# A change to a kernel

A Trainium2 kernel in raw Bass. Each change is traced through the code before it is run; then its result is given, and at the end why.

## The inputs

From the reference program:

~~~python
D_MODEL = 1024
BATCH = 1
SEQ = 512
DEPTH = 2
N_MIXERS = 2
CONV_CHANNELS = D_MODEL
CONV_WIDTH = 31
HEAD_DIM = 64
HEADS_PER_GROUP = 4
DILATION_PAIRS = ((128, 1), (512, 4), (2048, 16))
N_GROUPS = len(DILATION_PAIRS)
N_HEADS = N_GROUPS * HEADS_PER_GROUP
D_ATTN = N_HEADS * HEAD_DIM
N_BUCKETS = 32
REL_MAX_DISTANCE = 2048
D_FF = -(-8 * D_MODEL // (3 * 256)) * 256
EPS = 1e-6
N_CONV_LAYERS = (DEPTH + 1) // 2
N_ATTN_LAYERS = DEPTH // 2
NEG_INF = -1e30
DEPTH_2 = 1
RET_HEADS = 8
DSA_HEADS = 8
RET_WIDTH = RET_HEADS * HEAD_DIM
DSA_WIDTH = DSA_HEADS * HEAD_DIM
MIX_WIDTH = RET_WIDTH + DSA_WIDTH
IDX_HEADS = 8
IDX_DIM = 64
TOPK_MAX = 256
RET_CHUNK = 128
Q_BLOCK = 128
D_FF_2 = 2816
CONV_WIDTH_2 = 3
ROPE_THETA = 10000.0
IN_SIZES = (RET_WIDTH, RET_WIDTH, RET_WIDTH, RET_WIDTH,
            DSA_WIDTH, HEAD_DIM, HEAD_DIM,
            IDX_HEADS * IDX_DIM, IDX_DIM, IDX_HEADS)
_drawn_inputs = setup_inputs
def setup_inputs(seed=0):
    out = dict(first_inputs(seed))
    for name, value in second_inputs(seed + 1).items():
        if name != "x":
            out[name + "_2"] = value
    return out
def setup_inputs(seed=0):
    import zlib
    import numpy as np
    out = dict(_drawn_inputs(seed))
    spreads = {}
    factors = {'conv_b_pw1': 2.685,
     'conv_ln_b': 3.103,
     'mix_norm_post_2': 3.507,
     'ffn_norm_pre_2': 3.483,
     'ffn_norm_post_2': 5.084,
     'conv_b_2': 7.058}
    for name, (base, spread) in spreads.items():
        noise = np.random.default_rng([zlib.crc32(name.encode()), seed]).standard_normal(out[name].shape)
        drawn = base * np.exp(spread * noise) if base else spread * noise
        out[name] = __import__('jax').numpy.asarray(drawn.astype(out[name].dtype))
    for name, factor in factors.items():
        out[name] = (out[name] * factor).astype(out[name].dtype)
    return out
~~~

## The kernel

This version passes the check below. Parts that the changes do not touch are left out, as marked.

~~~python
import concourse.bass as bass
from concourse import mybir
from concourse.alu_op_type import AluOpType as ALU
from contextlib import ExitStack
F32 = mybir.dt.float32
F32R = mybir.dt.float32r
ACT = mybir.ActivationFunctionType
AX = mybir.AxisListType
P = 128
SEQ = 512
D_MODEL = 1024
DT = D_MODEL // P
CONV_WIDTH = 31
FF_TILES = 22
FF_HALF = FF_TILES // 2
# ... lines 16 to 21 left out
          ("qkv", 9, 8), ("wo", 4, 6),
          ("gu1a", 11, 8), ("dn1a", 4, 11), ("gu1b", 11, 8), ("dn1b", 4, 11),
          ("inp", 13, 8), ("wout", 4, 8),
          ("gu2a", 11, 8), ("dn2a", 4, 11), ("gu2b", 11, 8), ("dn2b", 4, 11)]
VECS = [("norm_mix0", 8), ("norm_mix1", 8), ("norm_ffn0", 8), ("norm_ffn1", 8), ("final", 8),
        ("b_pw1", 16), ("w_dw", CONV_WIDTH * 8), ("b_dw", 8), ("ln_g", 8), ("ln_b", 8), ("b_pw2", 8),
        ("mix_pre", 8), ("mix_post", 8), ("ffn_pre", 8), ("ffn_post", 8), ("conv3_w", 3 * 44), ("conv3_b", 44), ("masks", 8)]
MIX0, FFN0, MIX1, FFN1, FINAL, MIX_POST, FFN_PRE, FFN_POST = range(8)
X_BASE = {FFN0: 0, MIX1: 8, FFN1: 16, FINAL: 24, FFN_PRE: 40}
H_BASE = {MIX0: 0, FFN0: 8, MIX1: 16, FFN1: 24, FINAL: 32, FFN_PRE: 40}
Y_BASE = {MIX_POST: 0, FFN_POST: 8}
SS_ADDS = [4, 7, 7, 7, 7, 5, 7, 5]
POOL_LAST = 2
LN_PAIR = 4
LN_SUMS = [m for m in range(DT) if m != LN_PAIR + 1]
TOKEN_NORMS = [MIX0, MIX_POST, FFN_PRE, FFN_POST]
COPIED_NORMS = [FFN_PRE, FFN_POST]
SS_BASE = [sum(SS_ADDS[:n]) for n in range(8)]
HALF_TOKENS = SEQ // 2
HD = 64
GROUP_HEADS = 4
BUCKETS = 32
NEG = -1e30
DIAG = 384
TOPK = 128
RET_HEADS = 8
# ... lines 48 to 65 stand in the diff
    for t in range(6):
        if 2 * t < GROUP_HEADS:
            jobs.append((t, [(0, 0, 128, [0]), (1, 128, 256, [0, 1])]))
            jobs.append((t, [(2, 0, 256, [1, 2]), (3, 256, 256, [2, 3])]))
        else:
            jobs.append((t, [(b, 128 * b, 128, [b]) for b in range(4)]))
    return jobs
QKV_UNITS = [("q", 0), ("k", 0), ("v", 0), ("q", 1), ("k", 1), ("q", 2), ("k", 2), ("v", 1), ("v", 2)]
QKV_BANKS = [0, 2] + [0] * 7
QKV_TILES = {"v": 0, "q": 6, "k": 12}
SCORES_AT = [34, 46, 58, 70, 82, 94, 114, 121]
EXP_AT = [39, 51, 63, 75, 87, 99, 118, 125]
TURN_AT = [44, 56, 68, 80, 92, 104, 124, 131]
VALUES_AT = [52, 60, 72, 84, 126, 134, 141]
VT_AT = [42, 50, 122, 129, 137]
PAIR_AT = {61: 0, 85: 1, 128: 2, 136: 3}
ROWS_AT = {1: 108, 2: 132}
FACTORS_AT = 133
SPREAD_AT = [136, 137, 139, 141]
PT_TILES = [(0, 1), (2, 3), (0, 1), (2, 3), (6, 7), (4, 5), (0, 1), (2, 3)]
DSA_JOBS = [(b, t) for b in range(4) for t in range(4)]
RET_JOBS = [(t, mb) for t in range(RET_HEADS // 2) for mb in range(4)]
INP_KINDS = ["kv", "iq", "iq", "aq", "aq", "rk", "rq", "rv", "rk", "rq", "rv", "rg", "rg"]
INP_BANKS = [(2, 3), (0, 1), (6, 7)] + [(0, 1)] * 9 + [(0, 3)]
ROPE_UNITS = [j for j, k in enumerate(INP_KINDS) if k in ("iq", "rq", "rk", "aq")]
RAW_UNITS = [0] + ROPE_UNITS
# ... lines 92 to 103 left out
class Layer:
    def __init__(self, name, n, kt, base):
        self.name, self.n, self.kt, self.base = name, n, kt, base
# ... lines 107 to 134 left out
def build(nc, a, out):
    layers, base = {}, 0
    for name, n, kt in LAYERS:
        layers[name] = Layer(name, n, kt, base)
        base += n
    units = base
# ... lines 141 to 147 left out
    with ctx:
# ... lines 149 to 186 left out
        PADDED = SEQ + CONV_WIDTH - 1 + 2
        U = sb("U", [P, DT, PADDED], at=arena)
        CV = sb("CV", [P, DT, SEQ], at=arena + 2 * FF_HALF * SEQ * 4)
# ... lines 190 to 206 left out
        onehot = sb("onehot", [BUCKETS + 1, 3, DIAG], at=h_at)
        table = sb("table", [BUCKETS + 1, 12], at=h_at + 4608)
# ... lines 209 to 240 left out
        CV2 = sb("CV2", [P, SEQ], at=arena + 32256 + 2048 * 5)
# ... lines 242 to 249 left out
        tap_hi = sb("tap_hi", [P, CONV_WIDTH * DT], F32R, at=arena + 68352)
        tap_lo = sb("tap_lo", [P, CONV_WIDTH * DT], F32R, at=arena + 69344)
# ... lines 252 to 256 left out
        PS = [ctx.enter_context(nc.psum_tensor(f"PS{i}", [P, SEQ], F32)) for i in range(8)]
        AUX = PS[4:8]
# ... lines 259 to 304 left out
        acc_ready = sem("acc_ready")
# ... lines 306 to 318 left out
        pool_tap = sem("pool_tap")
# ... lines 320 to 327 left out
        pads_set = sem("pads_set")
        xn_made = sem("xn_made")
        conv_step = sem("conv_step")
        conv_made = sem("conv_made")
        ln_sum = sem("ln_sum")
# ... lines 333 to 443 left out
        gu_base = {f"gu{l}{h}": 22 * l + 11 * k for l in range(3) for k, h in enumerate("ab")}
        @block.sync
        def _(sp):
            def load(L, src, j):
                u = j.plus(L.base)
# ... lines 449 to 453 left out
            def swap_kv():
                for i, dst in enumerate((KK, II)):
# ... lines 456 to 484 left out
            for k, L in enumerate(order):
# ... lines 486 to 529 left out
        def _(pe):
            def after(made, base):
                return lambda k: (made, base + k + 1)
# ... lines 533 to 540 left out
            def products(b, kt, half, x_hi, x_lo, between=None):
# ... lines 542 to 545 left out
                last.then_inc(acc_ready, 1)
                if between is not None:
                    between()
            def both_halves(b, kt, x_hi, x_lo, ready):
                for k in range(kt):
                    pe.wait_ge(*ready(k))
                    for half in range(2):
                        last = product(b, kt, half, k, x_hi, x_lo)
                        if k == kt - 1:
                            last.then_inc(acc_ready, 1)
            def unit(L, j, x_hi, x_lo, ready=None, between=None, beside_second=None):
                u = j.plus(L.base)
# ... lines 558 to 565 left out
            def rms_sum(n):
# ... lines 567 to 569 left out
                nc.tensor.matmul(AUX[0][:], ones, SSUM[:], start=True, stop=True).then_inc(stat_ready, 1)
            def token_sum(n):
                pe.wait_ge(std_made, n)
                for part in range(3):
# ... lines 574 to 578 left out
                    for b in range(4):
                        last = nc.tensor.matmul(AUX[0][:, b:b + 1], tokens(src, b), ones[:, 0:1],
# ... lines 581 to 585 left out
            def first_sum():
                for k in range(DT // 2):
                    pe.wait_ge(ss_made, k + 1)
                    for b in range(4):
                        last = nc.tensor.matmul(AUX[0][:, b:b + 1], tokens(FIRST_SQ[2 * k], b), ones[:, 0:1],
# ... lines 591 to 610 left out
            def last_unit(L):
                u = L.base + L.n - 1
                pe.wait_ge(w_lo, u + 1)
                pe.wait_ge(acc_free, u - 1)
                for q in range(2):
                    if q:
                        pe.wait_ge(acc_free, u)
                    for half in range(2):
# ... lines 619 to 629 left out
                        last.then_inc(acc_ready, 1)
            def last_sum(q):
                pe.wait_ge(std_made, FFN_POST + q)
                for x in range(3):
# ... lines 634 to 638 left out
                    for b in (2 * q, 2 * q + 1):
                        last = nc.tensor.matmul(AUX[3 * q][:, b:b + 1], tokens(src, b), ones[:, 0:1],
                                                start=(x == 0 and b == 2 * q), stop=(x == 2 and b == 2 * q + 1))
                last.then_inc(stat_ready, 1)
            def last_spread(q):
                pe.wait_ge(r_made, FFN_POST + 1 + q)
                for bank in (AUX[1], AUX[2]):
# ... lines 646 to 648 left out
            def bias_products():
                pe.wait_ge(tab_in, 32)
                pe.wait_ge(pads_set, 2)
                pe.wait_ge(const2_in, 16)
                pe.wait_ge(acc_free, layers["pw2"].base)
                for g in range(3):
                    nc.tensor.matmul(PS[1 + g][0:GROUP_HEADS, 0:DIAG], table[:, GROUP_HEADS * g:GROUP_HEADS * (g + 1)],
                                     onehot[:, g, :], start=True, stop=True).then_inc(fvec_ps, 1)
            def conv_tap(n):
                m, t = PE_TAPS[n]
# ... lines 659 to 662 left out
                if n in (0, *PE_ENDS):
# ... lines 664 to 668 left out
                nc.tensor.matmul(AUX[p % 2][:], d_hi, x_hi, start=n in (0, *PE_ENDS), stop=False)
                nc.tensor.matmul(AUX[p % 2][:], d_hi, x_lo, start=False, stop=False)
                nc.tensor.matmul(AUX[p % 2][:], d_lo, x_hi, start=False, stop=t == CONV_WIDTH - 1).then_inc(conv_pe, 1)
            L = layers["pw1"]
            pe.wait_ge(eps_set, 3)
            zero_products(4)
            pe.wait_ge(const_in, 16)
            first_sum()
            zero_products(1)
            pe.wait_ge(r_made, MIX0 + 1)
            token_spread(AUX[1], r_ps)
            zero_products(3)
            for k in range(L.kt):
                if k == 0:
                    pe.wait_ge(first_lo, 1)
                if k == DT // 2:
                    pe.wait_ge(w_lo, 1)
                pe.wait_ge(h_lo_made, k + 1)
                for half in range(2):
                    last = product(0, L.kt, half, k, H_hi, H_lo)
                    if k == L.kt - 1:
                        last.then_inc(acc_ready, 1)
            for j in range(1, L.n):
                pe.wait_ge(w_lo, j + 1)
                if j >= 2:
                    pe.wait_ge(acc_free, j - 1)
                for half in range(2):
                    for k in range(L.kt):
                        last = product(j % 2, L.kt, half, k, H_hi, H_lo)
                        if k == L.kt - 1:
# ... lines 699 to 705 stand in the diff
            nc.tensor.matmul(PS[0][:], ones, SSUM[:], start=True, stop=False)
            for m in MEAN_PE:
# ... lines 708 to 714 stand in the diff
            last.then_inc(ln_sum_ready, 1)
            pe.wait_ge(fvec_made, 3)
            for n, m in enumerate(LN_SUMS):
                if m == LN_PAIR:
                    pe.wait_ge(xc_made, DT + 1)
                else:
                    pe.wait_ge(xc_sq, m + 1)
                nc.tensor.matmul(PS[1][:], ones, LN_SQ[m % 4], start=(n == 0), stop=(n == len(LN_SUMS) - 1)).then_inc(ln_var_ready, 1)
            pe.wait_ge(const2_in, 16)
            idle_products(PS[2], 7)
            linear("pw2", HID_hi, HID_lo, ready=after(ln_lo_made, 0))
            def three_units(L):
                pe.wait_ge(w_lo, L.base + 2)
                pe.wait_ge(acc_free, L.base)
                for k in range(L.kt + 1):
                    if k < L.kt:
                        pe.wait_ge(h_lo_made, H_BASE[FFN_PRE] + k + 1)
                        for half in range(2):
                            last = product(L.base % 2, L.kt, half, k, H_hi, H_lo)
                            if k == L.kt - 1:
                                last.then_inc(acc_ready, 1)
                    if k:
                        last = product(1 - L.base % 2, L.kt, 0, k - 1, H_hi, H_lo)
                        if k == L.kt:
                            last.then_inc(acc_ready, 1)
                for k in range(L.kt):
                    last = product(1 - L.base % 2, L.kt, 1, k, H_hi, H_lo)
                    if k == L.kt - 1:
                        last.then_inc(acc_ready, 1)
                    if k == 3:
                        pe.wait_ge(ss_made, SS_BASE[FFN_PRE] + SS_ADDS[FFN_PRE])
                        pe.wait_ge(std_made, FFN_PRE)
                        for b in range(4):
                            tok = nc.tensor.matmul(AUX[0][:, b:b + 1], tokens(SSUM, b), ones[:, 0:1], start=(b == 0), stop=(b == 3))
                        tok.then_inc(stat_ready, 1)
                pe.wait_ge(w_lo, L.base + 3)
                for half in range(2):
                    for k in range(L.kt):
                        last = product(L.base % 2, L.kt, half, k, H_hi, H_lo, 6 + half)
                        if k == L.kt - 1:
                            last.then_inc(acc_ready, 1)
                        if half == 0 and k == 2:
                            pe.wait_ge(r_made, FFN_PRE + 1)
                            token_spread(AUX[1], r_ps)
# ... lines 759 to 773 left out
            def value_transposes(t):
# ... lines 775 to 777 left out
                elif t:
# ... lines 779 to 796 left out
            def chunks(n):
                return [(blk, c + P * i, key) for blk, c, w, keys in JOBS[n][1] for i, key in enumerate(keys)]
            def dilated_transposes(n):
                if n == 0:
                    pe.wait_ge(std_made, MIX1 + 1)
                for i in range(2):
# ... lines 803 to 805 left out
                    for x, (blk, c, key) in enumerate(chunks(n)):
                        last = nc.tensor.transpose(T_BANK[i][:, x * P:(x + 1) * P], LE[:, 2 * (n % 2) + i, c:c + P], ident)
                    last.then_inc(pt_ps, 1)
            def dilated_values(n):
# ... lines 810 to 815 left out
                for x, (blk, c, key) in enumerate(ch):
                    first = x == 0 or ch[x - 1][0] != blk
                    end = x + 1 == len(ch) or ch[x + 1][0] != blk
                    for i in range(2):
                        lo = HD * i
                        last = nc.tensor.matmul(PV_BANK[lo:lo + HD, blk * P:(blk + 1) * P], VT[:, t, key, lo:lo + HD],
                                                PT1[PT_TILES[n][i]][:, x * P:(x + 1) * P], start=first, stop=end)
# ... lines 823 to 858 left out
            for j in range(1, L.n):
                u = L.base + j
# ... lines 861 to 863 left out
                for half in range(2):
                    if j >= 2:
                        pe.wait_ge(qkv_made, (0 if j == 2 else 2 * (j - 1)) + half + 1)
                    for k in range(L.kt):
                        last = product(u % 2, L.kt, half, k, H_hi, H_lo, QKV_BANKS[j] + half)
                        if k == L.kt - 1:
                            last.then_inc(acc_ready, 1)
                        beside_qkv(SLOTS * j + 8 * half + k)
            L = layers["wo"]
            pe.wait_ge(w_lo, L.base + 1)
            pe.wait_ge(l_made, 16)
            for k in range(L.kt):
# ... lines 876 to 883 left out
                for half in range(2):
                    last = product(L.base % 2, L.kt, half, k, HID_hi, HID_lo)
                    if k == L.kt - 1:
                        last.then_inc(acc_ready, 1)
# ... lines 888 to 891 left out
            def kv_transposes():
                pe.wait_ge(std_made, FINAL + 1)
                for i in range(2):
                    pe.wait_ge(inp_taken, i + 1)
                    for b in range(4):
                        last = nc.tensor.transpose(AUX[i][:, b * P:(b + 1) * P], A2[i][:, b * P:(b + 1) * P], ident)
                    last.then_inc(kv_tr, 1)
            def index_scores(p):
# ... lines 900 to 906 left out
                for i in range(2):
                    lo, w = HD * i, P * (b + 1)
                    nc.tensor.matmul(AUX[(2 * p + i) % 4][:, 0:w], IQ[lo:lo + HD, t, b * P:(b + 1) * P],
# ... lines 910 to 922 left out
            def dsa_transposes(n, i):
# ... lines 924 to 927 left out
                elif n:
# ... lines 929 to 973 left out
            def beside(g):
                if g == STAT_AT:
                    pe.wait_ge(ssum2, 8)
                    nc.tensor.matmul(AUX[1][:], ones, SSUM2[:], start=True, stop=True).then_inc(stat2_ready, 1)
# ... lines 978 to 1005 left out
            for j in range(1, L.n):
                u = L.base + j
# ... lines 1008 to 1010 left out
                for half in range(2):
# ... lines 1012 to 1017 left out
                    for k in range(L.kt):
                        last = product(u % 2, L.kt, half, k, H_hi, H_lo, INP_BANKS[j][half])
                        if k == L.kt - 1:
                            last.then_inc(acc_ready, 1)
                        beside(SLOTS * j + 8 * half + k)
            L = layers["wout"]
            pe.wait_ge(w_lo, L.base + 1)
            pe.wait_ge(inp_taken, 25)
            for k in (4, 5, 6, 7, 0, 1, 2, 3):
# ... lines 1027 to 1030 left out
                for half in range(2):
                    last = product(L.base % 2, L.kt, half, k, H_hi, H_lo, first=4, last=3)
                    if k == 3:
                        last.then_inc(acc_ready, 1)
            steps(pe, L.n, lambda j: None if j.i is None and j.c == 0 else unit(L, j, H_hi, H_lo), first=1)
            u = L.base + L.n - 1
# ... lines 1037 to 1040 left out
            token_spread(AUX[1], r_ps)
# ... lines 1042 to 1046 left out
        def split_hi(act, L, j):
            u = j.plus(L.base + 2)
# ... lines 1049 to 1052 left out
        def hi_of(act, u, kt):
# ... lines 1054 to 1056 left out
            if u.i is not None or u.c >= 2:
                act.wait_ge(acc_ready, u.v(2, -2))
            nc.scalar.activation(W_hi[b][:, 0:n], W_raw[b][:, 0:n], ACT.Copy).then_inc(w_hi, 1)
        @block.scalar
        def _(act):
# ... lines 1062 to 1098 left out
            def token_std(n):
                act.wait_ge(stat_ready, n + 1)
                nc.scalar.activation(STD4[:], AUX[0][:, 0:4], ACT.Sqrt, bias=epst[:], scale=1.0 / D_MODEL).then_inc(std_made, 1)
            def std(n):
                act.wait_ge(stat_ready, n + 1)
                nc.scalar.activation(STD[:], AUX[0][:], ACT.Sqrt, bias=epst[:], scale=1.0 / D_MODEL).then_inc(std_made, 1)
            def first_square(m):
                nc.scalar.activation(FIRST_SQ[m], X[:, m, :], ACT.Square).then_inc(sq_made, 1)
            def normed_hi(m):
                act.wait_ge(xn_made, m + 1)
                nc.scalar.activation(H_hi[:, m, :], CV[:, m, :], ACT.Copy, scale=vec("norm_mix0", m)).then_inc(h_hi_made, 1)
            warm_table(ACT.Sqrt)
            for m in range(DT):
                if m % 2 == 0:
                    act.wait_ge(x_in[m // 2], 16)
                first_square(m)
            token_std(MIX0)
            act.wait_ge(first_in, 16)
            nc.scalar.activation(W_hi[0][:, 0:FIRST_COLS], W_raw[0][:, 0:FIRST_COLS], ACT.Copy).then_inc(w_half, 1)
            act.wait_ge(gain_in, 16)
            for m in range(DT):
                if m == 3:
                    act.wait_ge(raw_in[0], 16)
                    nc.scalar.activation(W_hi[0][:, FIRST_COLS:2 * FIRST_COLS], W_raw[0][:, FIRST_COLS:2 * FIRST_COLS],
                                         ACT.Copy).then_inc(w_hi, 1)
                normed_hi(m)
                if m == 5:
                    hi_of(act, At(1), kts[1])
            act.wait_ge(vec_in, 16)
            act.dma_start(cmat[:, 2:9, :], a["cmat"][:, 2:9, :]).then_inc(const2_in, 16)
            nc.scalar.activation(tap_hi[:], vecs[:, vec_at["w_dw"]:vec_at["w_dw"] + CONV_WIDTH * DT], ACT.Copy).then_inc(w_parts, 1)
            L = layers["pw1"]
            act.wait_ge(eps_set, 2)
            def take_conv():
                act.wait_ge(conv_pe, PE_ENDS[0])
                m = PE_TILES[0][0]
                nc.scalar.activation(CV[:, m, :], AUX[0][:], ACT.Identity, bias=vec("b_dw", m)).then_inc(conv_pe_taken, 1)
# ... lines 1136 to 1142 stand in the diff
                nc.scalar.activation(TAP[k % len(TAP)], U[:, m, t:t + SEQ], ACT.Copy,
                                     scale=vec("w_dw", t * DT + m)).then_inc(act_scaled, 1)
            def conv_hi(p):
                m = PE_TILES[p][0]
                act.wait_ge(glu_made, m + 1)
                if p >= 2:
                    act.wait_ge(conv_pe, PE_ENDS[p - 2])
                n = SEQ + CONV_WIDTH - 1
                nc.scalar.activation(UP_hi[:, p % 2, 0:n], U[:, m, 0:n], ACT.Copy).then_inc(u_hi, 1)
            def diagonals(c):
                if c == 0:
                    act.wait_ge(w_parts, 2)
                if c >= CHUNK_BUFS:
                    act.wait_ge(conv_pe, CHUNK * (c - CHUNK_BUFS + 1))
                for x, (m, t) in enumerate(PE_TAPS[CHUNK * c:CHUNK * (c + 1)]):
                    for dst, tap in ((D_hi, tap_hi), (D_lo, tap_lo)):
                        w = tap[:, t * DT + m:t * DT + m + 1].bitcast(F32)
                        last = nc.scalar.activation(dst[c % CHUNK_BUFS][:, x, :], ident, ACT.Copy, scale=w)
                last.then_inc(diag_made, 1)
            def glu_gate(j):
                act.wait_ge(acc_ready, 2 * j + 2)
                if j >= 2:
                    act.wait_ge(glu_made, j - 1)
                nc.scalar.activation(GATE[j % 2][:], PS[2 * (j % 2) + 1][:], ACT.Sigmoid, bias=vec("b_pw1", At(DT + j))).then_inc(gate_act, 1)
            scaled = [0]
            def scaled_taps(count):
                for k in range(scaled[0], min(scaled[0] + count, len(SCALED))):
                    scaled_tap(k)
                    scaled[0] = k + 1
            def take_bias(g):
                act.wait_ge(fvec_ps, g + 1)
                nc.scalar.activation(fvec[:, g, :], PS[1 + g][0:GROUP_HEADS, 0:DIAG], ACT.Copy).then_inc(fvec_made, 1)
            warm_table(ACT.Sigmoid)
            for j in range(L.n):
# ... lines 1177 to 1193 stand in the diff
            split_hi(act, L, At(L.n - 1))
            for g in range(3):
                take_bias(g)
            act.wait_ge(fvec_made, 3)
            act.dma_start(bias_rows.rearrange("(g h) d -> h g d", h=GROUP_HEADS), fvec[:]).then_inc(rows_out, 16)
            warm_table(ACT.Sqrt)
            for m in range(DT):
                act.wait_ge(xc_made, m + 1)
                if m >= 4:
                    act.wait_ge(ln_var_ready, m - 3)
                nc.scalar.activation(LN_SQ[m % 4], CV[:, m, :], ACT.Square).then_inc(xc_sq, 1)
            act.wait_ge(ln_var_ready, len(LN_SUMS))
            nc.scalar.activation(STD[:], PS[1][:], ACT.Sqrt, bias=epst[:], scale=1.0 / D_MODEL).then_inc(ln_std, 1)
            warm_table(ACT.Silu)
            for m in range(DT):
                act.wait_ge(ln_scaled, m + 1)
                nc.scalar.activation(CV[:, m, :], CV[:, m, :], ACT.Silu, bias=vec("ln_b", m), scale=vec("ln_g", m)).then_inc(ln_act, 1)
                act.wait_ge(ln_act, m + 1)
                nc.scalar.activation(HID_hi[:, m, :], CV[:, m, :], ACT.Copy).then_inc(ln_hi_made, 1)
            act.wait_ge(rows_out, 16)
            act.dma_start(bias_scratch, bias_rows.unsqueeze(0).to_broadcast([P, 12, DIAG])).then_inc(scr_out, 16)
            def add_steps(name, norm=None, gain=None):
                L = layers[name]
                def step(j):
                    split_hi(act, L, j)
                    if norm is None:
# ... lines 1220 to 1237 left out
            def last_hi(part):
                u = At(layers["wout"].base + layers["wout"].n + 1)
                n = kts[u.c] * COLS // 2
                if part == 0:
                    act.wait_ge(raw_in[u.parity], u.half(16, 16))
                    act.wait_ge(acc_ready, u.v(2, -2))
# ... lines 1244 to 1265 left out
            def load_bias():
                act.wait_ge(scr_out, 16)
                t = bias_scratch.tensor
                def diagonals(h, rows, n):
                    return bass.AP(t, h * DIAG + rows - 1, [[12 * DIAG - 1, rows], [DIAG, GROUP_HEADS], [1, n]])
                act.dma_start(B0[:], diagonals(0, P, 2 * P)).then_inc(bias_in, 16)
                act.dma_start(B1[:], diagonals(4, P, P)).then_inc(bias_in, 16)
                act.wait_ge(pads_set, 3)
                for r in range(4):
                    act.dma_start(B2[32 * r:32 * r + 32, :, 32 * r:32 * r + 32], diagonals(8, 32, 32)).then_inc(bias_in, 16)
# ... lines 1276 to 1278 left out
            def dilated_exp(n):
                t, blks = JOBS[n]
                for i in range(2):
                    act.wait_ge(nm_made, 2 * n + i + 1)
                    for x, (blk, c, w, keys) in enumerate(blks):
# ... lines 1284 to 1287 left out
            def keys_first(n):
# ... lines 1289 to 1291 left out
                elif n >= 6:
# ... lines 1293 to 1331 left out
            def raw_copy(j, half):
                i = RAW_UNITS.index(j)
                act.wait_ge(acc_ready, 2 * (L.base + j) + half + 1)
                if j == 0:
                    dst = A2[half]
                else:
# ... lines 1338 to 1340 left out
                    elif j >= 3:
# ... lines 1342 to 1344 left out
            def index_relu(p):
# ... lines 1346 to 1348 left out
                for n in (2 * p, 2 * p + 1):
# ... lines 1350 to 1355 left out
                    nc.scalar.activation(buf[n % 4], AUX[n % 4][:, 0:w], ACT.Relu).then_inc(idx_rel, 1)
# ... lines 1357 to 1404 left out
            def beside(g):
                if g == STAT_AT:
                    act.wait_ge(stat2_ready, 1)
                    nc.scalar.activation(STD[:], AUX[1][:], ACT.Sqrt, bias=eps2t[:], scale=1.0 / D_MODEL).then_inc(std2_made, 1)
                    act.wait_ge(stat_ready, FINAL + 1)
                    nc.scalar.activation(RF[:], AUX[0][:], ACT.Sqrt, bias=epst[:], scale=1.0 / D_MODEL).then_inc(std_made, 1)
# ... lines 1411 to 1445 left out
            def mixed_hi(k):
# ... lines 1447 to 1449 left out
                else:
                    act.wait_ge(acc_ready, 2 * (L.base + L.n))
# ... lines 1452 to 1466 left out
            def conv_gate_steps(name, j0, norm=None):
                L, q0 = layers[name], gu_base[name]
                def step(j):
                    if norm is None or j.i is not None or j.c != 1:
                        split_hi(act, L, j)
                    if j.i is None and j.c == 0 and norm is not None:
# ... lines 1473 to 1475 left out
                        nc.scalar.activation(R[:], AUX[1][:], ACT.Copy).then_inc(r_copied, 1)
                    q = q0 - 44
                    for i, y in enumerate((T_g, T_u)):
# ... lines 1479 to 1495 left out
            def last_std(q):
                act.wait_ge(stat_ready, FFN_POST + 1 + q)
                nc.scalar.activation(STD4[:, 2 * q:2 * q + 2], AUX[3 * q][:, 2 * q:2 * q + 2], ACT.Sqrt, bias=epst[:],
                                     scale=1.0 / D_MODEL).then_inc(std_made, 1)
            def last_scaled(q):
# ... lines 1501 to 1504 left out
                nc.scalar.activation(R[:, part(q)], AUX[2][:, part(q)], ACT.Copy).then_inc(r_copied, 1)
# ... lines 1506 to 1517 left out
                    act.wait_ge(x_ready, 48 + DT - POOL_LAST + m + 1)
                act.dma_start(out[:, m, part(1)], X[:, m, part(1)]).then_inc(out_done[1], 16)
        @block.gpsimd
        def _(pool):
            nc.gpsimd.memset(epst[:], EPS).then_inc(eps_set, 1)
            nc.gpsimd.memset(eps2t[:], EPS * EPS).then_inc(eps_set, 1)
            nc.gpsimd.memset(ZERO[:], 0.0).then_inc(eps_set, 1)
            nc.gpsimd.memset(U[:, :, 0:CONV_WIDTH - 1], 0.0).then_inc(pads_set, 1)
            pool.wait_ge(pads_set, 1)
            def add_square(n, m):
                if m.i is None and (m.c == 0 or m.c > SS_ADDS[n]):
                    return
                pool.wait_ge(sq_made, m.v(1, 8 * n + 1))
                if m.i is not None or m.c >= 2:
                    pool.wait_ge(ss_made, m.v(1, SS_BASE[n] - 1))
                nc.gpsimd.tensor_tensor(SSUM[:], SSUM[:], SQ[:, m.parity, :], ALU.add).then_inc(ss_made, 1)
                if n == FINAL:
                    pool.wait_ge(ssum2_sq, m.v(1, 1))
                    if m.i is not None or m.c >= 2:
                        pool.wait_ge(ssum2, m.v(1, -1))
                    nc.gpsimd.tensor_tensor(SSUM2[:], SSUM2[:], SQ2[:, m.parity, :], ALU.add).then_inc(ssum2, 1)
            L = layers["pw1"]
            pool.wait_ge(stat_ready, 1)
            def conv_lo(p):
                m = PE_TILES[p][0]
                pool.wait_ge(u_hi, p + 1)
                n = SEQ + CONV_WIDTH - 1
# ... lines 1545 to 1554 stand in the diff
                            pool.wait_ge(pool_tap, n)
# ... lines 1556 to 1570 stand in the diff
                pool.wait_ge(conv_made, MADE.index(m) + 1)
# ... lines 1572 to 1588 stand in the diff
            add_squares(FFN0)
            add_squares(MIX1)
            pool.wait_ge(std_made, MIX1 + 1)
            nc.gpsimd.memset(B2[:], NEG).then_inc(pads_set, 1)
            add_squares(FFN1)
            for m in range(6):
                add_square(FINAL, At(m))
            def rope(j):
                r = ROPE_UNITS.index(j)
                dst = {"iq": IQ, "rq": RQK, "rk": RQK, "aq": AQ}[INP_KINDS[j]]
                m0 = 4 * (INP_KINDS[j] == "rk") + 2 * (INP_KINDS[j] in INP_KINDS[:j])
                if r == 0:
                    pool.wait_ge(cr_made, 2)
                for i in range(2):
                    pool.wait_ge(sw_in[i], 64 * r + 64)
                    nc.gpsimd.tensor_tensor(TS[i][:], TS[i][:], CS[:, 1, :], ALU.mult).then_inc(rope_s, 1)
                    pool.wait_ge(inp_taken, 2 * j + 1 + i)
                    pool.wait_ge(rope_s, 2 * r + 1 + i)
                    nc.gpsimd.tensor_tensor(dst[:, m0 + i, :], dst[:, m0 + i, :], TS[i][:], ALU.add).then_inc(rope_made, 1)
            def kv_rotated():
                pool.wait_ge(cr_made, 2)
                for i, dst in enumerate((KK, II)):
                    pool.wait_ge(kv_in[i], 96)
                    nc.gpsimd.tensor_tensor(dst[:], dst[:], CS[:, 0, :], ALU.mult).then_inc(kv_rot, 1)
                    nc.gpsimd.tensor_tensor(TSK[:, i, :], TSK[:, i, :], CS[:, 1, :], ALU.mult).then_inc(kv_rot, 1)
                    pool.wait_ge(kv_rot, 2 * i + 2)
# ... lines 1615 to 1635 left out
            nc.gpsimd.memset(GP[:, :, 0:2], 0.0).then_inc(pads_set, 1)
            add_squares(FFN_POST)
            for q in range(2):
                pool.wait_ge(r_copied, COPIED_NORMS.index(FFN_POST) + 1 + q)
                for i in range(POOL_LAST):
                    m, n = DT - POOL_LAST + i, POOL_LAST * q + i
                    pool.wait_ge(act_scaled, len(SCALED) + n + 1)
                    nc.gpsimd.tensor_tensor(Y[:, m, part(q)], Y[:, m, part(q)], R[:, part(q)], ALU.mult).then_inc(pool_tap, 1)
                    pool.wait_ge(pool_tap, len(POOL_STEPS) + n + 1)
                    nc.gpsimd.tensor_tensor(X[:, m, part(q)], X[:, m, part(q)], Y[:, m, part(q)], ALU.add).then_inc(x_pool, 1)
        @block.vector
        def _(dve):
# ... lines 1648 to 1659 left out
            def split_lo(L, j):
                u = j.plus(L.base + 2)
# ... lines 1662 to 1670 left out
            def normed(m):
                if m == 0:
                    dve.wait_ge(r_ps, TOKEN_NORMS.index(MIX0) + 1)
                nc.vector.tensor_tensor(CV[:, m, :], X[:, m, :], AUX[1][:], ALU.mult).then_inc(xn_made, 1)
            def normed_lo(m):
                dve.wait_ge(h_hi_made, m + 1)
                nc.vector.scalar_tensor_tensor(out=H_lo[:, m, :], in0=CV[:, m, :], scalar=vec("norm_mix0", m),
                                               in1=H_hi[:, m, :].bitcast(F32), op0=ALU.mult, op1=ALU.subtract).then_inc(h_lo_made, 1)
            for k in range(DT // 2):
                dve.wait_ge(sq_made, 2 * k + 2)
                nc.vector.tensor_tensor(FIRST_SQ[2 * k], FIRST_SQ[2 * k], FIRST_SQ[2 * k + 1], ALU.add).then_inc(ss_made, 1)
            dve.wait_ge(std_made, MIX0 + 1)
            nc.vector.reciprocal(R4[:], STD4[:]).then_inc(r_made, 1)
            for m in range(4):
                dve.wait_ge(x_in[m], 16)
            normed(0)
            normed(1)
            dve.wait_ge(w_half, 1)
            nc.vector.tensor_tensor(W_lo[0][:, 0:FIRST_COLS], W_raw[0][:, 0:FIRST_COLS],
                                    W_hi[0][:, 0:FIRST_COLS].bitcast(F32), ALU.subtract).then_inc(first_lo, 1)
            dve.wait_ge(gain_in, 16)
            for m in range(DT):
                normed_lo(m)
                if m < DT - 2:
                    normed(m + 2)
                if m == 3:
                    dve.wait_ge(w_hi, 1)
                    nc.vector.tensor_tensor(W_lo[0][:, FIRST_COLS:2 * FIRST_COLS], W_raw[0][:, FIRST_COLS:2 * FIRST_COLS],
                                            W_hi[0][:, FIRST_COLS:2 * FIRST_COLS].bitcast(F32), ALU.subtract).then_inc(w_lo, 1)
            lo_of(At(1), kts[1])
# ... lines 1701 to 1727 stand in the diff
            def conv_join(p):
                m = PE_TILES[p][0]
                dve.wait_ge(conv_pe, PE_ENDS[p])
                nc.vector.tensor_tensor(CV[:, m, :], CV[:, m, :], AUX[p % 2][:], ALU.add).then_inc(conv_made, 1)
            dve.wait_ge(w_parts, 1)
            nc.vector.tensor_tensor(tap_lo[:], vecs[:, vec_at["w_dw"]:vec_at["w_dw"] + CONV_WIDTH * DT],
                                    tap_hi[:].bitcast(F32), ALU.subtract).then_inc(w_parts, 1)
            nc.vector.tensor_tensor(FG[:], vecs[:, vec_at["final"]:vec_at["final"] + DT],
                                    vecs[:, vec_at["mix_pre"]:vec_at["mix_pre"] + DT], ALU.mult).then_inc(fg_made, 1)
            dve.wait_ge(pads_set, 1)
            for j in range(L.n):
                dve.wait_ge(acc_ready, 2 * (L.base + j) + 2)
                dve.wait_ge(gate_act, j + 1)
                nc.vector.scalar_tensor_tensor(out=U[:, j, HALO:HALO + SEQ], in0=PS[2 * (j % 2)][:], scalar=vec("b_pw1", j),
                                               in1=GATE[j % 2][:], op0=ALU.add, op1=ALU.mult).then_inc(glu_made, 1)
                if j < L.n - 1:
                    split_lo(L, At(j))
                    dve.wait_ge(glu_made, j + 1)
                    conv(DVE_TAPS[j], j + 1)
            dve.wait_ge(glu_made, L.n)
            conv(len(todo), DT)
            conv_join(1)
            dve.wait_ge(ln_sum_ready, 1)
            for m in range(DT):
                nc.vector.scalar_tensor_tensor(out=CV[:, m, :], in0=PS[0][:], scalar=-1.0 / D_MODEL, in1=CV[:, m, :],
                                               op0=ALU.mult, op1=ALU.add).then_inc(xc_made, 1)
# ... lines 1754 to 1759 left out
            def ln_scale(m):
                nc.vector.tensor_tensor(CV[:, m, :], CV[:, m, :], T_g[:], ALU.mult).then_inc(ln_scaled, 1)
            for m in range(3):
                ln_scale(m)
            for m in range(DT):
# ... lines 1765 to 1767 left out
                nc.vector.tensor_tensor(HID_lo[:, m, :], CV[:, m, :], HID_hi[:, m, :].bitcast(F32),
                                        ALU.subtract).then_inc(ln_lo_made, 1)
            def add_steps(name, x0, norm=None, gain=None, bias=None):
                L = layers[name]
                def step(j):
                    u = j.plus(L.base)
                    b = u.parity
                    for half in range(2):
                        m = At(2 * j.c + half, None if j.i is None else j.i * 2)
                        dve.wait_ge(acc_ready, u.v(2, half + 1))
# ... lines 1778 to 1794 left out
            def gate_steps(name, norm=None):
                L, q0 = layers[name], gu_base[name]
                def step(j):
                    u = j.plus(L.base)
# ... lines 1799 to 1801 left out
                    dve.wait_ge(acc_ready, u.v(2, 1))
                    nc.vector.tensor_tensor(T_g[:], PS[2 * b][:], R[:], ALU.mult).then_inc(gate_in, 1)
                    dve.wait_ge(acc_ready, u.v(2, 2))
# ... lines 1805 to 1825 left out
            def taken_qkv(j, half):
                kind, g = QKV_UNITS[j]
                m = QKV_TILES[kind] + 2 * g + half
                dve.wait_ge(acc_ready, 2 * (L.base + j) + half + 1)
# ... lines 1830 to 1868 left out
            def take_pair(t):
                dve.wait_ge(pv_done, 1 + max(n for n, (x, _) in enumerate(JOBS) if x == t))
# ... lines 1871 to 1957 left out
            def taken(j, half):
                dve.wait_ge(acc_ready, 2 * (L.base + j) + half + 1)
# ... lines 1960 to 1963 left out
                elif j in ROPE_UNITS:
# ... lines 1965 to 2001 left out
            def kv_tokens():
                dve.wait_ge(kv_tr, 1)
                nc.vector.tensor_copy(AV[:], AUX[0][:].rearrange("p (b n) -> p b n", b=4)[:, :, HD:2 * HD]).then_inc(av_made, 1)
                dve.wait_ge(kv_tr, 2)
                nc.vector.tensor_scalar(IW[:], AUX[1][:].rearrange("p (b n) -> p b n", b=4)[:, :, HD:HD + 8],
# ... lines 2007 to 2012 left out
            def choose(n):
# ... lines 2014 to 2026 left out
                if i == 15:
# ... lines 2028 to 2031 left out
                    nc.vector.tensor_scalar(LEFT[:, b - 1, 0:w], LEFT[:, b - 1, 0:w], -NEG, None, ALU.mult).then_inc(mask_made, 1)
# ... lines 2033 to 2066 left out
            def beside(g):
# ... lines 2068 to 2071 left out
                if g == 3 * SLOTS + 12:
                    nc.vector.tensor_scalar(LEFT0[:], later, -NEG, None, ALU.mult).then_inc(mask_made, 1)
# ... lines 2074 to 2117 left out
            def y_steps(name, y0, add):
                L = layers[name]
                def step(j):
                    u = j.plus(L.base)
                    for half in range(2):
                        dve.wait_ge(acc_ready, u.v(2, half + 1))
# ... lines 2124 to 2150 left out
            def last_lo(part):
                u = At(layers["wout"].base + layers["wout"].n + 1)
# ... lines 2153 to 2159 left out
            def add_normed(n, gain):
# ... lines 2161 to 2168 left out
                for m in range(DT):
                    if m >= 2:
                        dve.wait_ge(x_ready, 40 + m - 1)
                    t = AUX[2 + m % 2]
                    nc.vector.scalar_tensor_tensor(out=t[:], in0=Y[:, m, :], scalar=vec(gain, m), in1=AUX[1][:],
# ... lines 2174 to 2181 left out
            def conv_gate_steps(name, j0, norm=None):
                L, q0 = layers[name], gu_base[name]
                q = q0 - 44
                def step(j):
                    u = j.plus(L.base)
# ... lines 2187 to 2189 left out
                    if first:
# ... lines 2191 to 2195 left out
                        dve.wait_ge(pads_set, 4)
                    for i in range(2):
                        dve.wait_ge(acc_ready, u.v(2, 1 + i))
# ... lines 2199 to 2201 left out
                    for i, y in enumerate((T_g, T_u)):
# ... lines 2203 to 2205 left out
                    for i, y in enumerate((T_g, T_u)):
# ... lines 2207 to 2216 left out
            def last_y(q, half):
                m = DT - 2 + half
                dve.wait_ge(acc_ready, 2 * units - 1 + 2 * q + half)
# ... lines 2220 to 2224 left out
            def last_add(q, tiles):
                dve.wait_ge(r_ps, TOKEN_NORMS.index(FFN_POST) + 1 + 2 * q)
                for m in tiles:
# ... lines 2228 to 2231 left out
                    nc.vector.scalar_tensor_tensor(out=t, in0=Y[:, m, part(q)], scalar=vec("ffn_post", m), in1=AUX[1][:, part(q)],
# ... lines 2233 to 2244 left out
def constants(np):
# ... lines 2246 to 2257 left out
    onehot = np.zeros((BUCKETS + 1, 3, DIAG), f)
    for g, (dilation, zero, far) in enumerate(((1, 2 * P - 1, P), (4, P - 1, P - 1), (16, 31, 31))):
        for x in range(DIAG):
            dist = zero - x
            if not 0 <= dist <= far:
                onehot[BUCKETS, g, x] = 1
# ... lines 2264 to 2266 left out
            onehot[n if n < 16 else min(large, BUCKETS - 1), g, x] = 1
# ... lines 2268 to 2282 left out
def kernel(**inputs):
# ... lines 2284 to 2306 left out
    at = {"q": 0, "k": 768, "v": 1536}
# ... lines 2308 to 2332 left out
    arrays["vecs"] = np.concatenate([tiles(parts[n]) for n, _ in VECS if n in parts] + [arrays.pop("masks")], 1)
# ... lines 2334 to 2342 left out
~~~

## The check

Each version is built for the chip and then run in the instruction-level simulator with its race detector on. The run must end, and the outputs must be finite and agree with the reference within bounds. A version can fail by a data race, a semaphore race, a deadlock, NaN or inf, wrong values, a read of memory that it has not written, or a refusal by the build. The simulator fills memory that was never written with NaN and refuses most reads of bytes that still belong to an earlier tile.

## Change 1, to the kernel above

~~~diff
--- before.py
+++ after.py
@@ -48,18 +48,19 @@
 PE_TILES = [(4, 0), (6, 10)]
 PE_TAPS = [(m, t) for m, t0 in PE_TILES for t in range(t0, CONV_WIDTH)]
 PE_ENDS = [n + 1 for n, (m, t) in enumerate(PE_TAPS) if t == CONV_WIDTH - 1]
-DVE_TILES = [(0, CONV_WIDTH), (2, CONV_WIDTH), (3, CONV_WIDTH), (6, 10), (7, CONV_WIDTH)]
+DVE_TILES = [(0, 8, CONV_WIDTH), (2, 0, CONV_WIDTH), (3, 0, CONV_WIDTH), (6, 0, 10), (7, 0, CONV_WIDTH)]
 DVE_TAPS = [12] * 7
-POOL_TILES = [(1, CONV_WIDTH), (5, CONV_WIDTH)]
-POOL_STEPS = [(m, t) for m, end in POOL_TILES for t in range(end + 1)]
-POOL_ENDS = [n + 1 for n, (m, t) in enumerate(POOL_STEPS) if (m, t) in POOL_TILES]
-SCALED = [n for n, (m, t) in enumerate(POOL_STEPS) if t >= 2 and (m, t) not in POOL_TILES]
+POOL_TILES = [(0, 8), (1, CONV_WIDTH), (5, CONV_WIDTH)]
+POOL_STEPS = [(m, t) for m, end in POOL_TILES for t in range(end + (end == CONV_WIDTH))]
+POOL_ENDS = [len([x for x in POOL_STEPS if x[0] <= m]) for m, end in POOL_TILES]
+SCALED = [n for n, (m, t) in enumerate(POOL_STEPS) if t >= (1 if m == 0 else 2) and t < CONV_WIDTH]
 CHUNK, CHUNK_BUFS = 6, 4
 CHUNKS = (len(PE_TAPS) + CHUNK - 1) // CHUNK
-PRODUCTS_WITH = [0, 8, 7, 7, 7, 8, 8, 8]
-CHUNKS_WITH = {0: [0, 1], 2: [2], 4: [3]}
+PRODUCTS_WITH = [7, 7, 7, 8, 7, 8, 3]
+PRODUCTS_BEHIND = 4
+CHUNKS_WITH = {0: [0], 2: [1], 3: [2], 5: [3]}
 MEAN_POOL = [0, 1, 2, 3]
-MEAN_PE = [4, 5, 7, 6]
+MEAN_PE = [4, 7, 6, 5]
 MADE = [0, 2, 3, (6, 10), 7, 6]
 def dilated_jobs():
     jobs = []
@@ -699,7 +700,7 @@
                             last.then_inc(acc_ready, 1)
             for n in range(len(PE_TAPS)):
                 conv_tap(n)
-                if n == len(PE_TAPS) - 1:
+                if n == PE_ENDS[0] + 5:
                     bias_products()
             pe.wait_ge(acc_free, L.n)
             pe.wait_ge(ln_sum, len(MEAN_POOL) - 1)
@@ -708,7 +709,7 @@
                 if m == 4:
                     pe.wait_ge(conv_pe_taken, 1)
                 elif m == 5:
-                    pe.wait_ge(pool_tap, POOL_ENDS[1])
+                    pe.wait_ge(pool_tap, POOL_ENDS[2])
                 else:
                     pe.wait_ge(conv_made, MADE.index(m) + 1)
                 last = nc.tensor.matmul(PS[0][:], ones, CV[:, m, :], start=False, stop=(m == MEAN_PE[-1]))
@@ -1136,7 +1137,7 @@
             def scaled_tap(k):
                 n = SCALED[k]
                 m, t = POOL_STEPS[n]
-                if t == 2:
+                if t == (1 if m == 0 else 2):
                     act.wait_ge(glu_made, m + 1)
                 if k >= len(TAP):
                     act.wait_ge(pool_tap, SCALED[k - len(TAP)] + 1)
@@ -1177,17 +1178,17 @@
                 glu_gate(j)
                 if j < L.n - 1:
                     split_hi(act, L, At(j))
-                scaled_taps(PRODUCTS_WITH[j] // 2)
-                for c in CHUNKS_WITH.get(j, []):
-                    diagonals(c)
-                scaled_taps(PRODUCTS_WITH[j] - PRODUCTS_WITH[j] // 2)
+                    scaled_taps(PRODUCTS_WITH[j] - PRODUCTS_WITH[j] // 2)
+                    for c in CHUNKS_WITH.get(j, []):
+                        diagonals(c)
+                    scaled_taps(PRODUCTS_WITH[j] // 2)
                 if j in (4, 6):
                     conv_hi(j // 2 - 2)
             act.dma_start(onehot[:], a["onehot"]).then_inc(tab_in, 16)
             act.dma_start(table[0:BUCKETS, :], a["rel_bias"]).then_inc(tab_in, 16)
             for c in range(CHUNK_BUFS, CHUNKS):
                 diagonals(c)
-                scaled_taps(5)
+                scaled_taps(PRODUCTS_BEHIND)
                 if CHUNK * (c - CHUNK_BUFS + 1) > PE_ENDS[0] - CHUNK and CHUNK * (c - CHUNK_BUFS) <= PE_ENDS[0] - CHUNK:
                     take_conv()
             scaled_taps(len(SCALED))
@@ -1545,10 +1546,10 @@
                 nc.gpsimd.tensor_tensor(UP_lo[:, p, 0:n], U[:, m, 0:n], UP_hi[:, p, 0:n].bitcast(F32), ALU.subtract).then_inc(u_lo, 1)
             def taps(x):
                 m, end = POOL_TILES[x]
-                for n in range(POOL_ENDS[x] - end - 1, POOL_ENDS[x]):
+                for n in range(([0] + POOL_ENDS)[x], POOL_ENDS[x]):
                     t = POOL_STEPS[n][1]
-                    acc = CV2[:] if t % 2 else CV[:, m, :]
-                    if t < 2:
+                    acc = CV2[:] if t % 2 and end == CONV_WIDTH else CV[:, m, :]
+                    if n not in SCALED and t < 2:
                         if t == 0:
                             pool.wait_ge(vec_in, 16)
                             pool.wait_ge(glu_made, m + 1)
@@ -1556,15 +1557,22 @@
                         nc.gpsimd.tensor_scalar(acc, U[:, m, t:t + SEQ], vec("w_dw", t * DT + m), (vec("b_dw", m), None)[t],
                                                 ALU.mult, *((ALU.add,), ())[t]).then_inc(pool_tap, 1)
                         continue
-                    if t == end:
+                    if t == CONV_WIDTH:
                         pool.wait_ge(pool_tap, n)
                         nc.gpsimd.tensor_tensor(CV[:, m, :], CV[:, m, :], CV2[:], ALU.add).then_inc(pool_tap, 1)
                         continue
-                    if (m, t) == (POOL_TILES[1][0], 20):
+                    if (m, t) == (5, 10):
+                        pool.wait_ge(acc_ready, 2 * (L.base + L.n))
+                        pool.wait_ge(pool_tap, n)
+                        nc.gpsimd.memset(table[BUCKETS:BUCKETS + 1, :], NEG).then_inc(pads_set, 1)
+                        pool.wait_ge(pads_set, 2)
+                    if (m, t) == (5, 18):
                         conv_lo(1)
+                    if (m, t) == (5, 24):
+                        mean_add(3)
                     k = SCALED.index(n)
                     pool.wait_ge(act_scaled, k + 1)
-                    pool.wait_ge(pool_tap, n if t % 2 else n - 1)
+                    pool.wait_ge(pool_tap, n if t % 2 or m == 0 else n - 1)
                     nc.gpsimd.tensor_tensor(acc, acc, TAP[k % len(TAP)], ALU.add).then_inc(pool_tap, 1)
             def mean_add(i):
                 m = MEAN_POOL[i]
@@ -1572,17 +1580,13 @@
                 pool.wait_ge(ln_sum, i - 1)
                 nc.gpsimd.tensor_tensor(SSUM[:], SSUM[:], CV[:, m, :], ALU.add).then_inc(ln_sum, 1)
             taps(0)
+            taps(1)
             pool.wait_ge(conv_made, 1)
-            pool.wait_ge(pool_tap, POOL_ENDS[0])
+            pool.wait_ge(pool_tap, POOL_ENDS[1])
             nc.gpsimd.tensor_tensor(SSUM[:], CV[:, 0, :], CV[:, 1, :], ALU.add).then_inc(ln_sum, 1)
             mean_add(2)
             conv_lo(0)
-            taps(1)
-            mean_add(3)
-            pool.wait_ge(ln_sum, len(MEAN_POOL) - 1)
-            pool.wait_ge(acc_ready, 2 * (L.base + L.n))
-            nc.gpsimd.memset(table[BUCKETS:BUCKETS + 1, :], NEG).then_inc(pads_set, 1)
-            pool.wait_ge(pads_set, 2)
+            taps(2)
             def add_squares(norm):
                 for m in range(DT):
                     add_square(norm, At(m))
@@ -1701,27 +1705,32 @@
             dve.wait_ge(vec_in, 16)
             L = layers["pw1"]
             HALO = CONV_WIDTH - 1
-            todo = [(m, t, end) for m, end in DVE_TILES for t in range(end)]
+            todo = [(m, t, t0, end) for m, t0, end in DVE_TILES for t in range(t0, end)]
             taken_steps = [0]
             def conv(count, upto):
                 while count and todo and todo[0][0] < upto:
-                    m, t, end = todo.pop(0)
+                    m, t, t0, end = todo.pop(0)
                     acc = AUX[2 + t % 2][:]
                     w = vec("w_dw", t * DT + m)
                     src = U[:, m, t:t + SEQ]
-                    if t >= 2:
+                    if t >= t0 + 2:
                         dve.wait_ge(conv_step, taken_steps[0] - 1)
                     if t == 0:
                         i = nc.vector.tensor_scalar(acc, src, w, vec("b_dw", m), ALU.mult, ALU.add)
-                    elif t == 1:
+                    elif t < t0 + 2:
                         i = nc.vector.tensor_scalar(acc, src, w, None, ALU.mult)
                     else:
-                        dst = CV[:, m, :] if t == end - 1 else acc
+                        dst = CV[:, m, :] if t == end - 1 and t0 == 0 else acc
                         i = nc.vector.scalar_tensor_tensor(out=dst, in0=src, scalar=w, in1=acc, op0=ALU.mult, op1=ALU.add)
                     i.then_inc(conv_step, 1)
                     taken_steps[0] += 1
                     count -= 1
                     if t == end - 1:
+                        if t0:
+                            dve.wait_ge(pool_tap, POOL_ENDS[0])
+                            dve.wait_ge(conv_step, taken_steps[0])
+                            nc.vector.tensor_tensor(CV[:, m, :], CV[:, m, :], AUX[2 + t % 2][:], ALU.add).then_inc(conv_step, 1)
+                            taken_steps[0] += 1
                         dve.wait_ge(conv_step, taken_steps[0])
                         nc.vector.tensor_tensor(CV[:, m, :], CV[:, m, :], AUX[3 - t % 2][:], ALU.add).then_inc(conv_made, 1)
                         dve.wait_ge(conv_made, MADE.index(m if end == CONV_WIDTH else (m, end)) + 1)
~~~

### Trace

1. The diff in order.
   - Constants: `DVE_TILES` gains a start tap, and tile 0 becomes (0, 8, 31). `POOL_TILES` gains (0, 8). `POOL_STEPS`, `POOL_ENDS`, `SCALED`, `PRODUCTS_WITH`, `CHUNKS_WITH` and the order of `MEAN_PE` change.
   - PE: `bias_products()` moves to n == 36, and tile 5 waits on `POOL_ENDS[2]`.
   - ACT: the tile 0 products start at t = 1. Products and diagonals sit under `j < L.n - 1`, and 4 products follow each later chunk.
   - Pool: `taps` handles tile 0 in `CV[:, 0, :]`. The table memset and `mean_add(3)` move inside tile 5, `conv_lo(1)` moves there from (5, 20) to (5, 18), and a wait on `ln_sum` disappears.
   - DVE: tile 0 runs taps 8..30 and joins the Pool part from CV.

2. Counts. `POOL_STEPS` has 8 + 32 + 32 = 72 entries, so `POOL_ENDS` = [8, 40, 72]. `SCALED` has 7 + 29 + 29 = 65. The ACT loop issues 7+7+7+8+7+8+3 = 47 products over j = 0..6, and `PRODUCTS_WITH` has exactly seven entries. Chunks 4..8 allow 20 more, so 67 ≥ 65, and `scaled_taps` is clipped by `min`. `PE_ENDS` = [31, 52], so there are 9 chunks: 0..3 in the loop and 4..8 behind it. Every diagonal is made once.

3. Pool tile 0. Step n=0 waits `vec_in`, `glu_made` 1 and `pool_tap` 0, then writes CV[0] with the bias. For n=1, is the t<2 branch wrongly taken? `n not in SCALED` is false, so it falls through: k=0, `act_scaled` 1, `pool_tap` 1, then CV[0] += TAP[0]. `end` is 8, so `acc` is CV for odd t too. n=7 waits `pool_tap` 7. Every add waits for the previous one because of `or m == 0`. The t == 31 branch is never reached for tile 0.

4. Pool tiles 1 and 5. n=8 (t=0) waits `pool_tap` 8. n=9 writes CV2. n=10 (t=2) waits 9, so step 8 has landed. n=11 waits 11. n=39 (t=31) waits 39 and adds CV2. Tile 5 t=0 waits 40, so CV2 may be rewritten at n=41. All taps appear once.

5. Does the early write of CV[0] hit the normed x still being read? `normed_hi` and `normed_lo` read CV[0]. `glu_made` 1 follows `acc_ready` 2, which follows the PE's `h_lo_made` 8, and each of those followed `h_hi_made`. Both reads are complete. By address CV spans arena+45056 to 61440, CV2 ends at 44544, U ends at 17408 and `tap_hi` starts at 68352. No printed buffer collides.

6. Products at j=0. The old list gave 0 there, so TAP is now written one unit earlier, after `glu_made` 1. The declaration of TAP is left out, so what else holds those bytes cannot be settled. U[0]'s left pad is covered: DVE waited `pads_set` 1 before its gated product, and ACT waits on that product. Slot reuse keeps `act.wait_ge(pool_tap, SCALED[k - len(TAP)] + 1)`.

7. DVE tile 0. t=8 writes AUX[2] and t=9 writes AUX[3], both as plain products through `t < t0 + 2`. t=10 waits `conv_step` 1, so t=8 has landed. t=30 keeps `dst = acc` = AUX[2], since t0 is 8. Then come the waits `pool_tap` 8 and `conv_step` 23, CV[0] += AUX[2] as count 24, the wait for 24, and CV[0] += AUX[3] with `conv_made` 1. Even taps, odd taps and the Pool's eight are each added once, with one bias. Each instruction has at most one PSUM input.

8. Next DVE tiles. Tile 2 t=0 rewrites AUX[2] after the wait on `conv_made` 1. Its t=2 finds `taken_steps` = 26 and waits 25, the step of t=0, so the additional increment was counted. Tile 6 ends at t=9, odd: CV[6] takes AUX[3], then AUX[3-1] = AUX[2] is added. Tile 7 ends at t=30 with AUX[2] and then AUX[3]. Work by trip is 12, 11, 12, 12, 12, 12, 12, and the final call takes 43, which makes 126.

9. Can DVE at j=1 wait for ever on `pool_tap` 8? Pool needs `act_scaled` 7. ACT issues all seven at j=0, around `diagonals(0)`, whose `w_parts` 2 DVE gave before its loop. Reusing a TAP slot needs only earlier Pool steps. No cycle.

10. ACT against Pool later. k=36 is (5,2), the first product at j=5, and its gate `glu_made` 6 is fed by `glu_gate(5)` issued just before. Pool reaches tile 5 after `conv_made` 2, which DVE gives at j=4, and after `u_hi` 1 from ACT's j=4. Neither needs ACT's j=5.

11. The table memset at (5,10), n=50, waits `acc_ready` 16 and `pool_tap` 50. ACT has issued k up to 43 by j=5, enough for (5,9). The last pw1 unit needs split j=5 and earlier frees, none of which needs Pool step 50. The row lies in the H region, and `acc_ready` 16 says the PE has finished reading H. `pads_set` goes 1 to 2, while B2's 3 and GP's 4 come later on Pool.

12. PE taps. n=31 needs Pool's `conv_lo(1)` at (5,18), hence `act_scaled` 52. ACT has 47 after the loop, 51 after chunk 4 and 55 after chunk 5, whose diagonals need only `conv_pe` 12. Chunk 8 needs 30, and `take_conv` fires there with 31, all before tap 31. So PE and Pool progress.

13. `bias_products` at n=36: `tab_in` DMAs are issued before chunk 4, `pads_set` 2 comes from (5,10), already passed, and `acc_free` 8 frees PS[1..3]. AUX[1]'s open group is in another bank, so a `start=True` on PS[1..3] does not clear its written bits; the Trainium skill's PSUM page limits that clear to the output's own bank.

14. `mean_add(3)` at (5,24) waits `conv_made` 3, DVE's tile 3, finished just after the DVE loop with no dependence on this or later Pool steps or on later ACT work. It also waits `ln_sum` 2. The removed Pool wait for `ln_sum` 3 leaves SSUM's next writer to order; PE still waits `ln_sum` 3 before reading SSUM, and FFN0's squares follow from that result through pw2.

15. The mean on PE: tile 4 waits `conv_pe_taken`, 7 waits `conv_made` 5, 6 waits 6, and 5 waits `pool_tap` 72. `stop` follows the last list entry. DVE's centring waits for `ln_sum_ready`, after every reader of CV. Later Pool counts use `len(SCALED)` and `len(POOL_STEPS)`, so they shift with the lists; any unprinted absolute use cannot be checked.

16. Weighing: no fault follows from the printed lines. The riskiest new access is DVE's join onto CV[0] written by Pool, closed by `dve.wait_ge(pool_tap, POOL_ENDS[0])`. The remaining uncertainty is the unprinted placement of TAP, now written during the first unit. The forecast is that the version passes.

Verdict before the run: it passes the check (chance of passing: 84 in 100).

### Result

The version passed the check. It also gave the right result on a Trainium2 chip.

## Why change 1 passed

A near version failed with a data race:

~~~text
RaceCondition: Serialization hazard (Pool instruction with Q7 core 2 writing SBUF partitions 32-47 then Pool instruction with Q7 core 0 writing SBUF partitions 32-47): the earlier instruction is Pool instruction #62 and engine Pool is only synchronized with Pool instructions through #61 when the current instruction issues; two Q7 cores both reading, or both writing, the same 16 SBUF partitions at the same time can corrupt data and hang the Pool engine (seen on trn2 hardware). Make the Pool engine wait for the earlier instruction's completion before it issues the current one.
Earlier instruction:
[cut]
~~~

From that version to this one:

~~~diff
--- before.py
+++ after.py
@@ -1564,4 +1564,5 @@
                     if (m, t) == (5, 10):
                         pool.wait_ge(acc_ready, 2 * (L.base + L.n))
+                        pool.wait_ge(pool_tap, n)
                         nc.gpsimd.memset(table[BUCKETS:BUCKETS + 1, :], NEG).then_inc(pads_set, 1)
                         pool.wait_ge(pads_set, 2)
~~~

The place most likely to break is the memset of `table[BUCKETS:BUCKETS + 1, :]`, which starts at partition 32 and was moved into tile 5's run of adds. Pool's Q7 cores are counted from the operand's start partition, so core 0 writes partition 32. In the full-height adds around it, core 2 writes partitions 32-47.

The Trainium skill's GPSIMD page says that consecutive Pool instructions are no barrier between cores. The message supplies the deciding rule: two cores must not write the same 16 partitions at once, even at different addresses.

At (5, 10), n = 50. The add at n = 49 waited only for `pool_tap` 49, so its own completion was still open. The added `pool.wait_ge(pool_tap, n)` requires 50 and closes that. `pool.wait_ge(pads_set, 2)` then holds back the add that follows the memset.

The near version lacked only the first wait. Its message names a core 2 write, then a core 0 write, with Pool synchronized through #61 but not #62. The pair is the (5, 9) add and this memset: the memset is the instruction that starts at partition 32, and the one added wait, which stands directly before it, removed the fault.

Before the change, the memset stood after `mean_add(3)` and `pool.wait_ge(ln_sum, len(MEAN_POOL) - 1)`, which waited for the last Pool add.

The trace in hindsight. Step 11 came nearest: it counted n = 50 and noted that the memset "waits `acc_ready` 16 and `pool_tap` 50". It did not say why the second wait matters, since it treated the row only as bytes in the H region and never asked which Q7 core writes partition 32. Step 14 listed the removed `ln_sum` 3 wait but followed only SSUM, not the old memset's need for it. Step 16 named the DVE join onto CV[0] as the riskiest access; that join is closed as stated, but the near failure lay elsewhere. Step 6 (TAP's bytes) and step 15 (unprinted absolute counts) rested on left-out lines; the simulator pass and the right result on the chip show no fault from either in those runs.

To carry over. When a Pool instruction whose operand starts at a nonzero partition is moved among full-height Pool instructions, check that Pool waits for the completion of the one just before it, and that the next one waits for it, even when they touch different bytes.
